# A change to a kernel

A Trainium2 kernel in raw Bass. Each change is traced through the code before it is run; then its result is given, and at the end why.

## The inputs

From the reference program:

~~~python
D_MODEL = 1024
BATCH = 1
SEQ = 1024
DEPTH = 2
DEC_BATCH = 8
DEC_SEQ = 4
PAST_LEN = 2048
PAGE_SIZE = 128
HEAD_DIM = 64
SSD_HEADS = 8
SSD_INNER = SSD_HEADS * HEAD_DIM
SSD_GROUPS = 2
SSD_STATE = 64
SSD_CONV_W = 4
SSD_CONV_DIM = SSD_INNER + 2 * SSD_GROUPS * SSD_STATE
SSD_CHUNK = 128
ATT_HEADS = 4
ATT_WIDTH = ATT_HEADS * HEAD_DIM
IDX_HEADS = 4
IDX_DIM = 64
TOPK_MAX = 256
Q_BLOCK = 128
ROPE_THETA = 10000.0
CC_GROUPS = 4
CC_WIDTH = CC_GROUPS * HEAD_DIM
CC_CONV_W = 31
MIX_WIDTH = SSD_INNER + ATT_WIDTH + CC_WIDTH
D_FF = 2816
FFN_CONV_W = 3
ALPHA = (2 * DEPTH) ** 0.25
BETA = (8 * DEPTH) ** -0.25
EPS = 1e-5
IN_SIZES = (SSD_INNER, SSD_CONV_DIM, SSD_HEADS,
            ATT_WIDTH, ATT_WIDTH, ATT_WIDTH,
            IDX_HEADS * IDX_DIM, IDX_DIM, IDX_HEADS,
            2 * CC_WIDTH)
D_IN = sum(IN_SIZES)
kernel_name = 'hybrid_ssd_dsa_conformer_decoder_step'
~~~

The reference program's inputs, by name, type and shape:

~~~text
x_prompt: float32 [1, 1024, 1024]
x_sample: float32 [8, 4, 1024]
cache_k: float32 [160, 2, 128, 4, 64]
cache_v: float32 [160, 2, 128, 4, 64]
cache_kidx: float32 [160, 2, 128, 64]
page_table: int32 [8, 16]
state_ssm: float32 [8, 2, 8, 64, 64]
state_ssd_conv: float32 [8, 2, 3, 768]
state_cc_conv: float32 [8, 2, 30, 256]
state_ffn_conv: float32 [8, 2, 2, 5632]
ln0_g: float32 [1024]
ln0_b: float32 [1024]
w_in: float32 [2, 1024, 2892]
ssd_conv_w: float32 [2, 4, 768]
ssd_conv_b: float32 [2, 768]
ssd_dt_bias: float32 [2, 8]
ssd_a_log: float32 [2, 8]
ssd_d: float32 [2, 8]
ssd_norm_g: float32 [2, 512]
cc_conv_w: float32 [2, 31, 256]
cc_conv_b: float32 [2, 256]
cc_ln_g: float32 [2, 256]
cc_ln_b: float32 [2, 256]
w_out: float32 [2, 1024, 1024]
ln1_g: float32 [2, 1024]
ln1_b: float32 [2, 1024]
ffn_w_up: float32 [2, 1024, 5632]
ffn_conv_w: float32 [2, 3, 5632]
ffn_conv_b: float32 [2, 5632]
ffn_w_down: float32 [2, 2816, 1024]
ln2_g: float32 [2, 1024]
ln2_b: float32 [2, 1024]
~~~

## The kernel

This version passes the check below. Parts that the changes do not touch are left out, as marked.

~~~python
from contextlib import ExitStack
import numpy as np
import concourse.bass as bass
from concourse import mybir
F32 = mybir.dt.float32
I32 = mybir.dt.int32
BF16 = mybir.dt.bfloat16
F16 = mybir.dt.float16
F32R = mybir.dt.float32r
ALU = mybir.AluOpType
ACT = mybir.ActivationFunctionType
AX = mybir.AxisListType
D_MODEL, SEQ, DEPTH, DEC_BATCH, DEC_SEQ, PAST_LEN, PAGE = 1024, 1024, 2, 8, 4, 2048, 128
# ... lines 14 to 23 left out
PAGES = PAST_LEN // PAGE
# ... lines 25 to 53 left out
for _n, _w in (("ident", P), ("causal", P), ("causalT", P), ("tri", P), ("rot", P), ("dup", P), ("rotdup", P), ("swap", P),
               ("causalT_s", NS), ("tri_s", NS), ("block_s", NS), ("newmask", NS), ("rep", P), ("quarter", P), ("qsel", 4), ("below", 7), ("surplus", 7), ("repT", NS),
               ("hsel", IDX_HEADS), ("bsel", DEC_BATCH), ("cos", TOK), ("sin", TOK)):
    CONSTS[_n] = (_c, _w)
# ... lines 58 to 60 left out
    h = width - 1
    return h, h + SEQ, h + DEC_SEQ, h + SEQ + DEC_BATCH * (h + DEC_SEQ)
SSD_H, SSD_S0, SSD_SEG, SSD_LEN = seg(SSD_W)
CC_H, CC_S0, CC_SEG, CC_LEN = seg(CC_W)
FFN_H, FFN_S0, FFN_SEG, FFN_LEN = seg(FFN_W)
SLOT = KT * P
NSLOT = 4
ROWS = DEC_BATCH * 16
JOBS = [("in", T_KI), ("in", T_QI), ("dup",), ("rotdup",), ("turn",), ("in", T_QI + 1), ("rot", T_QI), ("rot", T_QI + 1)]
N_IDX = len(JOBS)
IN_ORDER = [T_GATE, T_GLU, T_GATE + 1, T_GLU + 1] + list(range(T_XBC, T_GATE)) + list(range(T_Z, N_IN))
for _j in IN_ORDER:
    if _j == T_Q:
        JOBS.append(("mean", "cc"))
    if _j == T_Q + 1:
        JOBS.append(("var", "cc"))
    JOBS.append(("in", _j))
    if _j - 1 in (T_K, T_K + 1, T_Q, T_Q + 1):
        JOBS.append(("rot", _j - 1))
N_A = len(JOBS)
JOBS.append(("var", "rms"))
THIRDS, WHOLE = 3, 2
BY_THIRD = range(WHOLE, KT)
JOBS += [("out", _j) for _j in range(WHOLE)]
JOBS += [("third", _t, _j) for _t in range(THIRDS) for _j in BY_THIRD]
_up = 0
for _g in range(GROUPS):
    _end = min(2 * FG * (_g + 1) + 2, 2 * FF)
    JOBS += [("up", _i) for _i in range(_up, _end)] + [("down", _g, _j) for _j in range(KT)]
    _up = _end
JOB = {name: n for n, name in enumerate(JOBS)}
STREAM = DEC_BATCH * PAGES // 4
IDX_LOADS = STREAM // 4
KEPT_APART = (1, 2)
LOADS = [("in", _j) for _j in range(T_XBC)] + [("kidx", _g) for _g in range(IDX_LOADS) if _g not in KEPT_APART]
LOADS += [("in", _j) for _j in IN_ORDER]
QUADS = DEC_BATCH // 4
FRESH_TICKS = [2 * PAGES * (_quad + 1) + 2 for _quad in range(QUADS)]
LOADS += [(_k, _g) for _k in ("key", "value") for _g in range(STREAM)]
LOADS += [n for n in JOBS if n[0] in ("out", "up", "down")]
SLOTS, ARRIVED = {}, {}
_sum = [0] * NSLOT
for _n, _name in enumerate(LOADS):
    SLOTS[_name] = _n % NSLOT
    _sum[_n % NSLOT] += {"kidx": 256, "key": 64, "value": 64}.get(_name[0], 16)
    ARRIVED[_name] = _sum[_n % NSLOT]
SPLIT = [n for n in JOBS if n[0] in ("out", "up", "down")]
NORM_TILES = {"cc": 2, "rms": 4}
NORM_BASE = {"cc": 0, "rms": 2}
BLOCKS = [(i, h) for i in range(NCHUNK) for h in range(ATT_HEADS)]
TURNED_AT, WEIGHED_AT = 4, 7
def turns_of_pair(p):
    return range(max(3 * (p - TURNED_AT), 0), min(max(3 * (p - TURNED_AT) + 3, 0), 9))
def exps_of_pair(p):
    return range(max(4 * (p - TURNED_AT + 1), 0), min(max(4 * (p - TURNED_AT + 1) + 4, 0), 2 * QUARTERS + QUADS))
def values_of_pair(p):
    return range(max(3 * (p - WEIGHED_AT), 0), min(max(3 * (p - WEIGHED_AT) + 3, 0), STREAM))
SCORED = [(i, t, k, min(512, (i + 1) * P - k)) for i in range(2, NCHUNK) for t in range(2) for k in range(0, (i + 1) * P, 512)]
SCANNED = (3, 4, 5, 6, 7)
SCAN_SCALE = 2.0 ** 24
BITS_OF_JOB = {_j: 2 for _j in range(T_XBC, T_K + 1)}
BITS_OF_JOB[T_K + 1] = 1
LAST_BITS = T_K + 1
assert sum(BITS_OF_JOB.values()) == 31
CHUNKS = [(c * P, P) for c in range(NCHUNK)] + [(SEQ, NS)]
NORM_SKIP = {"cc": 0, "rms": 1}
NORM_ORDER = {"cc": 1, "rms": 2}
LN_FIRST = {"ln0": 0, "ln1": 0, "ln2": THIRDS}
IDX_SCALE, ATT_SCALE = HEAD ** -0.5, HEAD ** -0.5
WORK_SIZE = 25584
def build(nc, xT, w_in, w_out, w_up, w_down, vec, ln0, const, pages, cache_k, cache_v, cache_kidx,
          ssm_in, ssd_in, cc_in, ffn_in, yT, kT_out, v_out, ki_out, ssm_p, ssm_s, ssd_out, cc_out, ffn_out):
    ctx = ExitStack()
    with ctx:
        def sb(name, shape, dt=F32):
            return ctx.enter_context(nc.sbuf_tensor(name, shape, dt))
        def sem(name):
            return ctx.enter_context(nc.semaphore(name))
        def sb_twice(name, shape):
            with nc.sbuf_tensor(name, shape, F32) as plain:
                pass
            return plain, sb(name + "_parts", shape, F32R)
        X, X_PARTS = sb_twice("X", [P, KT, TOK])
        MIX, MIX_PARTS = sb_twice("MIX", [P, KT, TOK])
        VEC = sb("VEC", [P, NVEC])
        LN0 = sb("LN0", [P, 2 * KT])
        CONST = sb("CONST", [P, NCONST])
        PT = sb("PT", [1, DEC_BATCH * PAGES], I32)
        ONES = sb("ONES", [P, P])
# ... lines 150 to 152 left out
        RING, RING_PARTS = sb_twice("RING", [P, NSLOT, SLOT])
# ... lines 154 to 161 left out
        at = [0]
# ... lines 163 to 198 left out
        at[0] = xbc_at
# ... lines 200 to 202 left out
        at[0] = rest
        CC = view(2, CC_LEN)
        at[0] = qi_at
# ... lines 206 to 210 left out
        at[0] = rest
        RELU = view(SKEYS)
        at[0] = xbc_at
        half_stream = STREAM // 2
# ... lines 215 to 222 left out
        at[0] = VTOK_AT
        SCAN_ASIDE = [view((i + 1) * P // 2).bitcast(BF16) for i in SCANNED]
        assert at[0] <= VTOK_AT + (NCHUNK + 1) * 256
        at[0] = WORK_SIZE - 5 * len(SCANNED)
        SCAN_SUM, SCAN_LIMIT, SCAN_TRIED, SCAN_ONE, SCAN_NEXT = (view(len(SCANNED)) for _ in range(5))
        at[0] = qi_at
# ... lines 229 to 236 left out
        at[0] = rest
# ... lines 238 to 245 left out
        at[0] = xbc_at
# ... lines 247 to 253 left out
        at[0] = qi_at
# ... lines 255 to 257 left out
        at[0] = 0
# ... lines 259 to 266 left out
        HID = view(NHID, TOK)
        at[0] = hid_at
        HIDL = view(NHID, TOK, parts=True)
        at[0] = WORK_SIZE - 10 * THIRD
        ln_at = at[0]
        TOTAL, SQUARES, SUMSQ, RSTD = view(THIRDS, THIRD), view(2, THIRD), view(2, THIRD), view(THIRDS, THIRD)
        at[0] = ln_at + THIRDS * THIRD
        FOUR_SQUARES = view(4, THIRD)
        at[0] = u_at
        n_by_third = len(BY_THIRD)
        WOUT_HIGH = view(n_by_third, SLOT, parts=True)
        wout_at = at[0]
        WOUT = view(n_by_third, SLOT)
        at[0] = wout_at
        WOUT_LOW = view(n_by_third, SLOT, parts=True)
        assert at[0] <= ln_at
        def ring(name):
            return RING[:, SLOTS[name], :]
        def cache_page(name):
            return ring(name)[:, 0:1024].rearrange("p (j n) -> p j n", j=4)
        const_loaded, set_up, cleared, engines_done, acked = (sem(n) for n in (
            "const_loaded", "set_up", "cleared", "engines_done", "acked"))
        x_loaded, vector_first_step = [sem(f"x_loaded{t}") for t in range(THIRDS)], sem("vector_first_step")
        stage_done = sem("stage_done")
        full = [sem("bank_set_full0"), sem("bank_set_full1")]
        free = [sem("bank_set_free0"), sem("bank_set_free1")]
        loaded = [sem(f"slot_loaded{s}") for s in range(NSLOT)]
        vec_loaded, hist_loaded, stored = sem("vec_loaded"), sem("hist_loaded"), sem("stored")
        vector_step, scalar_step, pool_step = sem("vector_step"), sem("scalar_step"), sem("pool_step")
        hist_set, saved, conv_done, silu_done, cc_ready = (sem(n) for n in (
            "history_set", "states_saved", "conv_done", "silu_done", "cc_ready"))
        cc_convolved = sem("cc_convolved")
        ranked, scan_tried, scan_counted, scan_found, scan_next = (sem(n) for n in (
            "ranked", "scan_tried", "scan_counted", "scan_found", "scan_next"))
        soft_v, soft_a = sem("softplus_by_vector"), sem("softplus_by_scalar")
        ln_ready, ln_sq, ln_used, ln_std, ln_mul, ln_out = (sem(n) for n in (
            "norm_ready", "norm_squared", "norm_squares_used", "norm_rstd", "norm_scaled", "norm_out"))
        tot = {n: sem("third_" + n) for n in ("sum", "mean", "centred", "squared", "taken", "var", "rstd", "inverse",
                                              "scaled", "out")}
        idx_full, idx_relu, idx_added = sem("index_products"), sem("index_relu"), sem("index_added")
        tr_full, tr_used = sem("pages_turned"), sem("pages_used")
        tr_copied = [sem("even_pages_copied"), sem("odd_pages_copied")]
        kidx_apart = [sem("index_pages_loaded1"), sem("index_pages_loaded2")]
        v_used = sem("values_used")
        ssm_loaded = sem("ssm_loaded")
        k_turned, k_copied, k_used, k_fresh, k_kept = (sem(n) for n in (
            "keys_turned", "keys_copied", "keys_used", "fresh_keys_scored", "key_scores_kept"))
        ssd = {n: sem("ssd_" + n) for n in ("da", "cum", "seg", "ws", "turned", "taken", "scores", "sums", "decay",
                                            "weighed", "y", "h", "state", "masked", "first_group")}
        att = {n: sem("att_" + n) for n in ("scores", "inverted", "masked", "exp", "normed", "turned", "copied", "out",
                                            "out_read")}
        smp = {n: sem("sample_" + n) for n in ("swap", "q", "w", "wmat", "products", "relu", "scores", "kq", "repq",
                                               "chosen", "added", "max", "exp", "turned", "copied", "weighed", "outs",
                                               "out")}
        wout_loaded = [sem(f"w_out_loaded{j}") for j in BY_THIRD]
        first_low, wout_high, wout_low = sem("first_weights_low"), sem("w_out_high"), sem("w_out_low")
        w_high, w_low, in_high, in_low, hid_high, hid_low = (sem(n) for n in (
            "weights_high", "weights_low", "input_high", "input_low", "hidden_high", "hidden_low"))
        u_hist, u_conv, gate_done, hid_done, ffn_saved = (sem(n) for n in (
            "up_history", "up_convolved", "gate_done", "hidden_done", "ffn_state_saved"))
        layer_sems = range(stage_done.num, ffn_saved.num + 1)
        block = ctx.enter_context(nc.Block())
        def index_pages(g):
            return WHIGH_PLAIN[:, KEPT_APART.index(g), :] if g in KEPT_APART else ring(("kidx", g))
        def load_index_pages(eng, layer, g, first, n):
            dst = index_pages(g)
            done = kidx_apart[KEPT_APART.index(g)] if g in KEPT_APART else loaded[SLOTS[("kidx", g)]]
            for j in range(first, first + n):
                page = eng.value_load(PT[0:1, 16 * g + j:16 * g + j + 1], min_val=0, max_val=cache_k.shape[0] - 1)
                eng.dma_start(dst[:, j * HEAD:(j + 1) * HEAD], cache_kidx[page, layer, :, :]).then_inc(done, 16)
        def load_pages(eng, layer, name, pages_of_group):
            kind, g = name
            cache = {"key": cache_k, "value": cache_v}[kind]
            w = 256
            for j in pages_of_group:
                at_page = (4 * (g // PAGES) + j) * PAGES + g % PAGES
                page = eng.value_load(PT[0:1, at_page:at_page + 1], min_val=0, max_val=cache_k.shape[0] - 1)
                eng.dma_start(RING[:, SLOTS[name], j * w:(j + 1) * w], cache[page, layer, :, :]
                              ).then_inc(loaded[SLOTS[name]], 16)
        class Steps:
            def __init__(self, eng, s):
                self.eng, self.sem, self.n = eng, s, 0
            def mark(self, ins):
                ins.then_inc(self.sem, 1)
                self.n += 1
                return self.n
            def wait(self, mark):
                self.eng.wait_ge(self.sem, mark)
            def then_wait(self, ins):
                ins.then_inc(self.sem, 1)
                self.n += 1
                self.eng.wait_ge(self.sem, self.n)
        class Stages:
            def __init__(self, eng):
                self.eng, self.n = eng, 0
            def end(self):
                self.n += 1
                self.eng.drain().then_inc(stage_done, 1)
                self.eng.wait_ge(stage_done, 4 * self.n)
        def between_layers(eng):
            eng.drain().then_inc(engines_done, 1)
            eng.wait_ge(cleared, 1)
            eng.drain().then_inc(acked, 1)
        def key_bank(k):
            return bank((6, 2)[k % 2])
        def bank(b, n=512, rows=slice(0, P)):
            return PS[rows, 512 * b:512 * b + n]
        def job_psum(n, w=TOK, rows=slice(0, P), first=0):
            b = 3 * (n % 2) * 512 + first
            return PS[rows, b:b + w]
        def thirds(n):
            b = 3 * (n % 2) * 512
            return PS[:, b:b + 3 * 512].rearrange("p (a b) -> p a b", a=3)[:, :, 0:THIRD]
        def in_thirds(a):
            return a.rearrange("p (a b) -> p a b", a=3)
        def split_width(name):
            return min(FG, FF - name[1] * FG) if name[0] == "down" else KT
        def low_part(eng, m, done):
            w = split_width(SPLIT[m]) * P
            eng.wait_ge(w_high, m + 1)
            raw = ring(SPLIT[m])[:, 0:w]
            low = RING_PARTS[:, SLOTS[SPLIT[m]], 0:w]
            eng.tensor_tensor(low, raw, WHIGH[:, m % 2, 0:w].bitcast(F32), ALU.subtract).then_inc(done, 1)
        def await_full(eng, n):
            eng.wait_ge(full[n % 2], n // 2 + 1)
        def await_freed(eng, n):
            eng.wait_ge(free[n % 2], n // 2 + 1)
# ... lines 394 to 416 left out
        def _(sp):
# ... lines 418 to 422 left out
            with sp.Fori(0, DEPTH) as layer:
# ... lines 424 to 431 left out
                sp.sem_clear(cleared)
                def store(dst, src):
                    sp.dma_start(dst, src).then_inc(stored, 16)
                sp.dma_start(VEC[:, :], vec[layer, :, :]).then_inc(vec_loaded, 16)
                sp.dma_start(SSDH[:, :, :], ssd_in[layer, :, :, :]).then_inc(hist_loaded, 16)
                sp.dma_start(CCH[:, :, :], cc_in[layer, :, :, :]).then_inc(hist_loaded, 16)
                for n, name in enumerate(LOADS):
                    kind, slot = name[0], n % NSLOT
                    if name == ("kidx", 6):
                        sp.wait_ge(stage_done, 4 * 1)
                        store(ki_out[layer, :, :], KID[0:HEAD, :])
                    elif name == ("key", NSLOT):
                        sp.wait_ge(saved, 8)
                        store(ssd_out[layer, :, :, :], SSDO[:, :, :])
                        store(cc_out[layer, :, :, :], CCO[:, :, :])
                        sp.wait_ge(stage_done, 4 * 3)
                        sp.dma_start(HS[:, :, :, :], ssm_in[layer, :, :, :, :]).then_inc(ssm_loaded, 16)
                        for t in range(2):
                            store(kT_out[layer, t, :, :], KTL[:, t, :])
                        store(v_out[layer, 0:P, 0:NCHUNK, :], VTOK[:, 0:NCHUNK, :])
                        store(v_out[layer, 0:NS, NCHUNK, :], VTOK[0:NS, NCHUNK, :])
                    elif name == ("value", NSLOT):
                        sp.wait_ge(ssd["state"], NCHUNK)
                        store(ssm_p[layer, :, :, :], HP[:, :, :])
                        sp.wait_ge(ssd["state"], NCHUNK + 1)
                        store(ssm_s[layer, :, :, :, :], HS[:, :, :, :])
                    if name == ("up", NSLOT - WHOLE):
                        sp.wait_ge(stage_done, 4 * 5)
                        for i, j in enumerate(BY_THIRD):
                            sp.dma_start(WOUT[:, i, :], w_out[layer, j, :, :]).then_inc(wout_loaded[i], 16)
                        sp.dma_start(FFO[:, :, FFN_H:], ffn_in[layer, :, :, :]).then_inc(hist_loaded, 16)
                    if n >= NSLOT:
                        old = LOADS[n - NSLOT]
                        if old[0] in ("in", "out", "up", "down"):
                            await_full(sp, JOB[old])
                        elif old[0] == "value":
                            sp.wait_ge(v_used, old[1] + 1)
                        elif old[0] == "key":
                            sp.wait_ge(k_used, old[1] + 1)
                        else:
                            sp.wait_ge(tr_full, 4 * old[1] + 4)
# ... lines 473 to 479 stand in the diff
                        sp.dma_start(RING[:, slot, 0:KT * P], w_out[layer, name[1], :, :]).then_inc(loaded[slot], 16)
                    elif kind == "up":
                        sp.dma_start(RING[:, slot, 0:KT * P], w_up[layer, name[1], :, :]).then_inc(loaded[slot], 16)
                    else:
                        first, w = name[1] * FG * P, split_width(name) * P
                        sp.dma_start(RING[:, slot, 0:w], w_down[layer, name[2], :, first:first + w]
                                     ).then_inc(loaded[slot], 16)
                sp.wait_ge(ffn_saved, 2 * FF)
                store(ffn_out[layer, :, :, :], FFO[:, :, :])
                for t in range(THIRDS - 1):
                    sp.wait_ge(tot["out"], KT * (LN_FIRST["ln2"] + t + 1))
                    store(third_of(yT, t), third_of(X[:, :, :], t))
                sp.wait_ge(stored, 16 * 12)
                sp.wait_ge(stage_done, 4 * 6)
            store(third_of(yT, THIRDS - 1), third_of(X[:, :, :], THIRDS - 1))
            sp.wait_ge(stored, 16 * 13)
        @block.gpsimd
        def _(pool):
            pool.memset(ONES[:, :], 1.0)
            for n, t in MEAN.items():
                pool.memset(t[:, :], 1.0 / n)
            pool.memset(EPSC[:, :], EPS)
            pool.drain().then_inc(set_up, 1)
            pool.wait_ge(const_loaded, 48)
            with pool.Fori(0, DEPTH) as layer:
                between_layers(pool)
                stage = Stages(pool)
                stage.end()
                pool.memset(QIS_WMAT, 0.0).then_inc(pool_step, 1)
                pool.wait_ge(stored, 16 * 1)
                stage.end()
                pool.wait_ge(hist_loaded, 32)
                for t in range(6):
                    pool.memset(XBC[:, t, 0:SSD_H], 0.0)
                    pool.tensor_copy(samples(XBC[:, t, SSD_S0:], SSD_SEG, 0, SSD_H), by_sample(SSDH[:, t, :], SSD_H))
                for t in range(2):
                    pool.memset(CC[:, t, 0:CC_H], 0.0)
                    pool.tensor_copy(samples(CC[:, t, CC_S0:], CC_SEG, 0, CC_H), by_sample(CCH[:, t, :], CC_H))
                pool.drain().then_inc(hist_set, 1)
                pool.memset(SCAN_ONE.bitcast(I32), 1)
                for t in range(2):
                    await_freed(pool, JOB[("in", T_GLU + t)])
                    pool.tensor_copy(CCO[:, t, 0:CC_H], CC[:, t, SEQ:SEQ + CC_H])
                    pool.tensor_copy(by_sample(CCO[:, t, CC_H:], CC_H),
                                     samples(CC[:, t, CC_S0:], CC_SEG, DEC_SEQ, CC_H)).then_inc(saved, 1)
                for t in range(6):
                    await_freed(pool, JOB[("in", T_XBC + t)])
                    pool.tensor_copy(SSDO[:, t, 0:SSD_H], XBC[:, t, SEQ:SEQ + SSD_H])
                    pool.tensor_copy(by_sample(SSDO[:, t, SSD_H:], SSD_H),
                                     samples(XBC[:, t, SSD_S0:], SSD_SEG, DEC_SEQ, SSD_H)).then_inc(saved, 1)
                pool.drain()
                pool.wait_ge(scan_found, 1)
                pool.tensor_tensor(SCAN_NEXT.bitcast(I32), FOUND.bitcast(I32)[:, SCANNED[0] - 2:SCANNED[-1] - 1],
                                   SCAN_ONE.bitcast(I32), ALU.add).then_inc(scan_next, 1)
                pool.wait_ge(stored, 16 * 3)
                stage.end()
                pool.memset(KQ[:, :, :, :], 0.0).then_inc(pool_step, 1)
                pool.tensor_copy(IDENT16, c("ident"))
                pool.tensor_copy(CAUSAL16, c("causalT"))
                pool.tensor_copy(CAUSAL16_S[0:NS, :], c("causalT_s", NS))
                pool.memset(HP[:, :, :], 0.0).then_inc(pool_step, 1)
                stage.end()
                pool.memset(REPQ[:, :, :], 0.0).then_inc(pool_step, 1)
                for n, (i, h) in enumerate(BLOCKS):
                    pool.wait_ge(att["inverted"], n + 1)
                    s = SC[n % 4][:, 0:(i + 1) * P]
                    pool.tensor_scalar(s, s, RSUM[:, n:n + 1], 1.0, ALU.mult, ALU.mult).then_inc(att["normed"], 1)
                stage.end()
                for m in range(WHOLE, WHOLE + 2):
                    low_part(pool, m, w_low)
                await_full(pool, JOB[("third", THIRDS - 1, KT - 1)])
                for b in range(2):
                    pool.memset(U[:, b, 0:FFN_H], 0.0)
                pool.wait_ge(hist_loaded, 48)
                def set_history(i):
                    if i >= 2:
                        pool.wait_ge(u_conv, i - 1)
                        pool.wait_ge(ffn_saved, i - 1)
                    pool.tensor_copy(samples(U[:, i % 2, FFN_S0:], FFN_SEG, 0, FFN_H),
                                     by_sample(FFO[:, i, FFN_H:], FFN_H)).then_inc(u_hist, 1)
                set_history(0)
                for m in range(WHOLE, len(SPLIT)):
                    name = SPLIT[m]
                    if name[0] == "up":
                        i = name[1]
                        if i + 1 < 2 * FF:
                            set_history(i + 1)
                        await_freed(pool, JOB[name])
                        pool.tensor_copy(FFO[:, i, 0:FFN_H], U[:, i % 2, SEQ:SEQ + FFN_H])
                        pool.tensor_copy(by_sample(FFO[:, i, FFN_H:], FFN_H),
                                         samples(U[:, i % 2, FFN_S0:], FFN_SEG, DEC_SEQ, FFN_H)).then_inc(ffn_saved, 1)
                    if m + 2 < len(SPLIT):
                        low_part(pool, m + 2, w_low)
                    if name[0] == "up" and i % 2:
                        t = i // 2
                        b = t % NHID
                        pool.wait_ge(hid_high, t + 1)
                        pool.tensor_tensor(HIDL[:, b, :], HID[:, b, :], HIDH[:, b, :].bitcast(F32), ALU.subtract).then_inc(hid_low, 1)
                pool.wait_ge(ffn_saved, 2 * FF)
                stage.end()
        @block.tensor
        def _(pe):
            def product(n, stationary, moving, k_tiles):
                if n >= 2:
                    await_freed(pe, n - 2)
                for first, w in COLS:
# ... lines 586 to 589 left out
            def split_product(m, moving, await_moving=None):
# ... lines 591 to 594 left out
                for k in range(tiles):
                    if await_moving is not None:
                        await_moving(k)
                    w = slice(k * P, (k + 1) * P)
                    wh, wl = WHIGH[:, m % 2, w], RING_PARTS[:, SLOTS[name], w]
# ... lines 600 to 605 left out
            def split_third(n, dst, wh, wl, moving, t, await_moving=None):
                await_freed(pe, n - 2)
                for k in range(KT):
                    if await_moving is not None:
# ... lines 610 to 635 left out
            def weights(name):
                pe.wait_ge(loaded[SLOTS[name]], ARRIVED[name])
# ... lines 638 to 659 left out
            with pe.Fori(0, DEPTH) as layer:
                between_layers(pe)
                stage = Stages(pe)
                def project(n):
# ... lines 664 to 667 left out
                    elif name[0] == "in":
# ... lines 669 to 676 left out
                    elif name == ("mean", "cc"):
                        norm_mean("cc")
                    elif name == ("var", "cc"):
                        norm_var("cc")
                    elif name[0] in ("dup", "rotdup"):
                        await_freed(pe, JOB[("in", T_KI)])
                        product(n, lambda k: c(name[0], HEAD), lambda k: T0[0:HEAD, :], 1)
                    elif name[0] == "turn":
# ... lines 685 to 704 left out
                def turn_index(g):
                    whole, quarter = divmod(g, 4)
                    if quarter == 0:
                        if whole in KEPT_APART:
                            pe.wait_ge(kidx_apart[KEPT_APART.index(whole)], 256)
                        else:
                            pe.wait_ge(loaded[SLOTS[("kidx", whole)]], ARRIVED[("kidx", whole)])
# ... lines 712 to 718 left out
                for n, (i, t, k, w) in enumerate(SCORED):
                    if n >= 2:
                        pe.wait_ge(idx_relu, n - 1)
                    for odd in range(2):
                        r = slice(HEAD * odd, HEAD * odd + HEAD)
                        mm = pe.matmul(bank(2 * (n % 2) + odd, w), QI[r, t, i * P:(i + 1) * P], KID[r, k:k + w],
                                       start=True, stop=True)
                    mm.then_inc(idx_full, 1)
                    turn_index(n)
                pe.wait_ge(smp["q"], 1)
                pe.wait_ge(idx_relu, len(SCORED))
                turned = len(SCORED)
                for g in range(STREAM):
                    while turned < STREAM and (turned - len(SCORED)) * STREAM <= g * (STREAM - len(SCORED)):
                        turn_index(turned)
                        turned += 1
                    b, q = divmod(g, PAGES // 4)
                    pe.wait_ge(tr_copied[g % 2], g // 2 + 1)
                    for odd in range(2):
                        r = slice(HEAD * odd, HEAD * odd + HEAD)
                        mm = pe.matmul(bank(q // 2 * 2 + odd)[:, (q % 2) * 256:(q % 2) * 256 + 256],
                                       QIS[r, b * P:(b + 1) * P], KXT[g // half_stream][r, g % half_stream, :],
                                       start=b == 0 and q % 2 == 0, stop=b == DEC_BATCH - 1, skip_group_check=True)
                    mm.then_inc(tr_used, 1)
                for b in range(DEC_BATCH):
                    mm = pe.matmul(bank(4, NS), QIS[0:HEAD, b * P:(b + 1) * P], KID[0:HEAD, SEQ:TOK],
                                   start=b == 0, stop=b == DEC_BATCH - 1)
                mm.then_inc(smp["products"], 1)
                pe.wait_ge(smp["relu"], 1)
                pe.wait_ge(smp["wmat"], 1)
                for q in range(QUARTERS):
                    pe.matmul(bank(0, QKEYS), WMAT[:, q, :], RELU[:, q * QKEYS:(q + 1) * QKEYS],
                              start=q == 0, stop=q == QUARTERS - 1)
                mm = pe.matmul(bank(1, NS), WMAT[:, QUARTERS - 1, :], RELU[:, PAST_LEN:], start=True, stop=True)
                mm.then_inc(smp["scores"], 1)
                stage.end()
                for n in range(N_IDX, N_A):
                    project(n)
                stage.end()
                def turn_keys(k):
                    g, half = divmod(k, 2)
                    name = ("key", g)
                    if half == 0:
                        pe.wait_ge(loaded[SLOTS[name]], ARRIVED[name])
                    if k >= 2:
                        pe.wait_ge(k_copied, k - 1)
                    if k % 8 == 1:
                        pe.wait_ge(ssd["decay"], k // 8 + 1)
                    for j in (2 * half, 2 * half + 1):
                        for t in range(2):
                            mm = pe.transpose(key_bank(k)[:, (j % 2 * 2 + t) * P:(j % 2 * 2 + t + 1) * P],
                                              cache_page(name)[:, j, t * P:(t + 1) * P], c("ident"))
                    mm.then_inc(k_turned, 1)
                def score_keys(g):
                    quad, page = divmod(g, PAGES)
                    pe.wait_ge(k_copied, 2 * g + 2)
                    if g and page % 4 == 0:
                        pe.wait_ge(k_kept, 5 * quad + page // 4)
                    for t in range(2):
                        for j in range(4):
                            mm = pe.matmul(bank(7, 512, slice(32 * j, 32 * j + 32))[:, page % 4 * P:(page % 4 + 1) * P],
                                           KQ[:, 4 * quad + j, t, :], cache_page(("key", g))[:, j, t * P:(t + 1) * P],
                                           start=page % 4 == 0 and t == 0, stop=t == 1, skip_group_check=True)
                    mm.then_inc(k_used, 1)
                def score_fresh(quad):
                    pe.wait_ge(k_kept, 5 * quad + 4)
                    for t in range(2):
                        for j in range(4):
                            mm = pe.matmul(bank(7, NS, slice(32 * j, 32 * j + 32)), KQ[:, 4 * quad + j, t, :],
                                           KTL[:, t, SEQ:TOK], start=t == 0, stop=t == 1, skip_group_check=True)
                    mm.then_inc(k_fresh, 1)
                def key_tick(k):
                    if k < 2 * STREAM:
                        turn_keys(k)
                    if k % 2 and 1 <= k // 2 <= STREAM:
                        score_keys(k // 2 - 1)
                    if k in FRESH_TICKS:
                        score_fresh(FRESH_TICKS.index(k))
                def key_ticks(ch):
                    for k in range(8 * ch, min(8 * ch + 8, FRESH_TICKS[-1] + 1)):
                        key_tick(k)
                pe.wait_ge(ssd["da"], 1)
                pe.wait_ge(smp["kq"], 1)
                da = DA[:, 0:NCHUNK, :].rearrange("p c h -> p (c h)")
                pe.matmul(bank(1, 64), c("tri"), da, start=True, stop=True)
                pe.matmul(bank(1)[:, 64:128], ONES[:, :], da, start=True, stop=True)
                pe.matmul(bank(1, 512, slice(0, NS))[:, 128:136], c("tri_s", NS), DA[0:NS, NCHUNK, :], start=True, stop=True)
                pe.matmul(bank(1, 512, slice(0, NS))[:, 136:144], c("block_s", NS), DA[0:NS, NCHUNK, :], start=True, stop=True
                          ).then_inc(ssd["cum"], 1)
                def open_chunk(ch):
                    first, L = CHUNKS[ch]
                    cols, rows, last = slice(first, first + L), slice(0, L), ch == NCHUNK
                    if ch:
                        pe.wait_ge(k_copied, min(8 * ch, 2 * STREAM))
# ... lines 813 to 959 left out
                def weigh_values(g):
                    quad, page = divmod(g, PAGES)
                    name = ("value", g)
                    pe.wait_ge(loaded[SLOTS[name]], ARRIVED[name])
# ... lines 964 to 1014 left out
                def up_third(u, t):
                    name, n = ("up", u), JOB[("up", u)]
                    pe.wait_ge(w_low, u + 1)
                    mm = split_third(n, thirds(n)[:, t, :], WHIGH[:, (WHOLE + u) % 2, :], RING_PARTS[:, SLOTS[name], :], normed, t,
# ... lines 1019 to 1043 left out
        def _(act):
            def copy(dst, src):
                return act.activation(dst, src, ACT.Copy)
            def high_part(m):
# ... lines 1048 to 1050 left out
                act.wait_ge(loaded[SLOTS[name]], ARRIVED[name])
# ... lines 1052 to 1065 left out
            def ln_squares(name, t, ks):
                q = LN_FIRST[name] + t
                for k in ks:
                    act.wait_ge(tot["centred"], KT * q + k + 1)
                    if name == "ln1":
                        used = {0: 7 * q - 1, 1: 7 * q, 2: 7 * q + 1}.get(k, 7 * q + max(k - 2, 1))
# ... lines 1072 to 1084 left out
            def ln_out_parts(name, t, ks, gcol, bcol, params, high=None):
                q = LN_FIRST[name] + t
                for k in ks:
                    act.wait_ge(tot["scaled"], KT * q + k + 1)
                    src, bias, scale = ln_src(name, k, t), params[:, bcol + k:bcol + k + 1], params[:, gcol + k:gcol + k + 1]
                    if high is not None:
# ... lines 1091 to 1100 left out
            def norm(name, func, gcol, bcol, dst, params=VEC):
# ... lines 1102 to 1109 left out
                for k in range(tiles):
                    act.wait_ge(ln_mul, base + k + 1)
                    bias = 0.0 if bcol is None else params[:, bcol + k:bcol + k + 1]
# ... lines 1113 to 1117 left out
            with act.Fori(0, DEPTH) as layer:
# ... lines 1119 to 1130 left out
                def project(n):
# ... lines 1132 to 1140 left out
                    elif name == ("var", "cc"):
# ... lines 1142 to 1151 left out
                    elif j in (T_GATE, T_GATE + 1):
                        act.wait_ge(hist_set, 1)
                        act.activation(MIX[:, 6 + j - T_GATE, :], job_psum(n), ACT.Sigmoid).then_inc(f, 1)
                    elif T_Z <= j < T_K:
# ... lines 1156 to 1170 left out
                for n in range(N_IDX):
                    if n in (0, 2):
                        load_index_pages(act, layer, KEPT_APART[n // 2], 0, 16)
# ... lines 1174 to 1182 left out
                    act.activation(RELU[:, (n % 2) * SEQ:(n % 2) * SEQ + 2 * 512].rearrange("p (o k) -> p o k", o=2)[:, :, 0:w],
                                   bank(2 * (n % 2), 2 * 512).rearrange("p (o k) -> p o k", o=2)[:, :, 0:w],
                                   ACT.Relu, scale=IDX_SCALE).then_inc(idx_relu, 1)
                    if n % 2:
                        copy_turned_index(n)
                for g in range(len(SCORED) + 1, STREAM, 2):
                    copy_turned_index(g)
                act.wait_ge(smp["products"], 1)
                act.wait_ge(idx_added, len(SCORED))
                for half in range(2):
                    act.activation(
                        RELU[:, half * SEQ:(half + 1) * SEQ].rearrange("p (a o t) -> p a o t", o=2, t=P),
                        bank(2 * half, SEQ).rearrange("p (o a t) -> p a o t", o=2, t=P), ACT.Relu, scale=IDX_SCALE)
                act.activation(RELU[:, PAST_LEN:], bank(4, NS), ACT.Relu, scale=IDX_SCALE).then_inc(smp["relu"], 1)
                stage.end()
                scanned_bits = 0
                for n in range(N_IDX, N_A):
                    project(n)
                    for _ in range(BITS_OF_JOB.get(JOBS[n][-1], 0) if JOBS[n][0] == "in" else 0):
                        if scanned_bits == 0:
                            act.wait_ge(ranked, 1)
                        scanned_bits += 1
                        act.wait_ge(scan_tried, scanned_bits)
                        for s, i in enumerate(SCANNED):
                            w = (i + 1) * P
                            ins = act.activation(SCAN_ASIDE[s][:, 0:w], SEL[:, SEL_AT[i]:SEL_AT[i] + w], ACT.Sign,
                                                 bias=SCAN_TRIED[:, s:s + 1], scale=SCAN_SCALE,
                                                 accum_out=SCAN_SUM[:, s:s + 1])
                        ins.then_inc(scan_counted, 1)
                stage.end()
                def copy_keys(k):
                    g, half = divmod(k, 2)
                    act.wait_ge(k_turned, k + 1)
                    copy(ring(("key", g))[:, half * 512:(half + 1) * 512], key_bank(k)).then_inc(k_copied, 1)
                def key_tick(k):
                    if k < 2 * STREAM:
                        copy_keys(k)
                    g = k // 2 - 1
                    if k % 2 and g >= 0 and (g + 1) % 4 == 0 and g < STREAM:
                        quad, q = divmod(g // 4, QUARTERS)
                        act.wait_ge(k_used, g + 1)
                        copy(PAST[quad][:, q * QKEYS:(q + 1) * QKEYS], bank(7)).then_inc(k_kept, 1)
# ... lines 1225 to 1234 stand in the diff
                for ch, (first, L) in enumerate(CHUNKS):
                    rows = slice(0, L)
                    act.wait_ge(ssd["sums"], ch + 1)
                    if ch:
                        act.wait_ge(ssd["y"], ch)
                        act.wait_ge(ssd["state"], ch)
                    for h in range(SSD_HEADS):
                        act.activation(DEC[rows, h, 0:L], bank(2 + h // 4, 512, rows)[:, (h % 4) * P:(h % 4) * P + L],
                                       ACT.Exp, bias=NCUM[rows, ch, h:h + 1])
                    act.activation(E2[:, :, 0:L], bank(4).rearrange("p (j t) -> p j t", t=P)[:, :, 0:L],
                                   ACT.Exp).then_inc(ssd["decay"], 1)
                    for k in range(8 * ch, min(8 * ch + 8, FRESH_TICKS[-1] + 1)):
                        key_tick(k)
                norm("rms", ACT.Copy, V_RMSG, None, MIX[:, 0:4, :])
                stage.end()
                def exp(n):
                    i, h = BLOCKS[n]
                    keys = (i + 1) * P
                    act.wait_ge(att["masked"], n + 1)
                    act.activation(SC[n % 4][:, 0:keys], SC[n % 4][:, 0:keys], ACT.Exp, bias=NMAX[:, n:n + 1], scale=-1.0,
                                   accum_out=RSUM[:, n:n + 1]).then_inc(att["exp"], 1)
                def copy_turned(n):
                    i, h = BLOCKS[n]
                    keys = (i + 1) * P
                    act.wait_ge(att["turned"], n + 1)
                    if n >= 4:
                        act.wait_ge(att["out"], n // 2 - 1)
                    copy(PROBT[:, h, 0:keys], bank(4, keys)).then_inc(att["copied"], 1)
                def exp_sample(m):
                    if m == 0:
                        act.wait_ge(smp["max"], 1)
                    if m < 2 * QUARTERS:
                        quad, q = divmod(m, QUARTERS)
                        part, total = PAST[quad][:, q * QKEYS:(q + 1) * QKEYS], SSUMS[:, quad, q:q + 1]
                    else:
                        quad = m - 2 * QUARTERS
                        part, total = FRESH[:, quad, :], SSUMS[:, quad, QUARTERS:]
                    act.activation(part, part, ACT.Exp, bias=SMAX[:, quad:quad + 1], accum_out=total).then_inc(smp["exp"], 1)
                def copy_sample(m):
                    act.wait_ge(smp["turned"], m + 1)
                    if m == 0:
                        act.wait_ge(stored, 16 * 9)
# ... lines 1277 to 1284 left out
                for g in range(NSLOT):
                    load_pages(act, layer, ("value", g), (3,))
                for p in range(len(BLOCKS) // 2 + 1):
# ... lines 1288 to 1297 left out
                    for g in values_of_pair(p):
                        if g + NSLOT < STREAM:
                            act.wait_ge(v_used, g + 1)
                            load_pages(act, layer, ("value", g + NSLOT), (3,))
# ... lines 1302 to 1349 left out
        def _(dve):
# ... lines 1351 to 1402 left out
            with dve.Fori(0, DEPTH) as layer:
# ... lines 1404 to 1407 left out
                def convolve_by_taps(acc, src, taps, col, done):
# ... lines 1409 to 1416 left out
                    ins.then_inc(done, 1)
# ... lines 1418 to 1428 left out
                def spend(us, steps):
                    while us > 0 and steps:
                        spent = next(steps[0], None)
                        if spent is None:
# ... lines 1433 to 1440 left out
                def project(n):
                    name = JOBS[n]
                    if name == ("mean", "cc"):
                        while aside and aside[0] is not chosen:
                            spend(1, aside)
                        norm_centre("cc")
                    elif name == ("var", "cc"):
                        norm("cc")
                    elif name == ("in", T_KI):
# ... lines 1450 to 1464 left out
                    elif name[0] == "dup":
                        await_full(dve, n)
                        dve.tensor_tensor(KID, job_psum(n), c("cos"), ALU.mult).then_inc(free[n % 2], 1)
                    elif name[0] == "rotdup":
# ... lines 1469 to 1473 left out
                    elif name[0] == "turn":
# ... lines 1475 to 1482 left out
                    elif name[0] == "rot":
# ... lines 1484 to 1488 left out
                    elif T_XBC <= name[1] < T_GATE:
# ... lines 1490 to 1495 left out
                    elif T_GLU <= name[1] < T_Z:
# ... lines 1497 to 1507 left out
                    elif name[1] >= T_V:
# ... lines 1509 to 1560 left out
                for g in range(len(SCORED), STREAM, 2):
# ... lines 1562 to 1566 left out
                def choose():
# ... lines 1568 to 1583 left out
                    def count_all(op, limits, sets=sets):
                        def limit(j):
                            return 0.0 if limits is None else limits[:, j:j + 1]
# ... lines 1587 to 1669 left out
                def search(j):
                    for _ in range(BITS_OF_JOB.get(j, 0)):
# ... lines 1672 to 1831 left out
                dve.wait_ge(v_used, STREAM)
# ... lines 1833 to 1916 left out
                for m in range(WHOLE, len(SPLIT)):
# ... lines 1918 to 1938 left out
                    else:
# ... lines 1940 to 1948 left out
                        if g == GROUPS - 1:
# ... lines 1950 to 1953 left out
                            elif j:
# ... lines 1955 to 1962 left out
        at, w = CONSTS[name]
# ... lines 1964 to 2012 left out
def kernel(**inputs):
# ... lines 2014 to 2024 left out
    for l in range(DEPTH):
# ... lines 2026 to 2028 left out
        def per_tile(name, perm=None):
            x = _channels(a[name][l])
            x = x if perm is None else x[..., perm]
# ... lines 2032 to 2043 left out
    def state(name, perm=None):
        s = _channels(a[name])
        s = s if perm is None else s[..., perm]
# ... lines 2047 to 2066 left out
    args = [nc.dram_tensor(n, x.shape, mybir.dt.from_np(x.dtype), kind="ExternalInput").ap() for n, x in arrays.items()]
    args += [nc.dram_tensor(n, s, F32, kind="ExternalOutput").ap() for n, s in outs.items()]
# ... lines 2069 to 2081 left out
    def conv_of(x, h, perm=None):
        x = x.reshape(DEPTH, P, x.shape[2], 1 + DEC_BATCH, h)
        if perm is not None:
# ... lines 2085 to 2095 left out
~~~

## The check

Each version is built for the chip and then run in the instruction-level simulator with its race detector on. The run must end, and the outputs must be finite and agree with the reference within bounds. A version can fail by a data race, a semaphore race, a deadlock, NaN or inf, wrong values, a read of memory that it has not written, or a refusal by the build. The simulator fills memory that was never written with NaN and refuses most reads of bytes that still belong to an earlier tile. The race detector takes semaphore waits and drains, with what follows from them, as order. Queue order serves between TensorE's matmuls and transposes, except in the row-tile case below; on another engine it does not order a compute instruction's write after an earlier compute instruction's read, whatever the distance. It also counts as data races, when nothing orders them, two engines on one PSUM bank and 32-partition quadrant, reads included; two matmuls from different row tiles of one tiling mode into one bank and quadrant; and two Pool instructions in which different Q7 cores both read or both write the same 16 partitions, the cores being counted from each operand's start partition. A wait on an engine's compute instruction covers its earlier compute instructions. Most reads of SBUF or PSUM bytes last written under another tensor's name are refused, padding included.

## Change 1, to the kernel above

~~~diff
--- before.py
+++ after.py
@@ -473,7 +473,7 @@
                     if kind == "kidx":
                         load_index_pages(sp, layer, name[1], 0, 16)
                     elif kind in ("key", "value"):
-                        load_pages(sp, layer, name, (0, 1, 2, 3) if kind == "key" and name[1] < NSLOT else (0, 1, 2))
+                        load_pages(sp, layer, name, (0, 1, 2, 3) if kind == "key" else (0, 1, 2))
                     elif kind == "in":
                         sp.dma_start(RING[:, slot, 0:KT * P], w_in[layer, name[1], :, :]).then_inc(loaded[slot], 16)
                     elif kind == "out":
@@ -1225,10 +1225,6 @@
                     if k in FRESH_TICKS:
                         act.wait_ge(k_fresh, FRESH_TICKS.index(k) + 1)
                         copy(FRESH[:, FRESH_TICKS.index(k), :], bank(7, NS)).then_inc(k_kept, 1)
-                    ahead = k // 2 + 2
-                    if k % 2 and NSLOT <= ahead < STREAM:
-                        act.wait_ge(k_used, ahead - NSLOT + 1)
-                        load_pages(act, layer, ("key", ahead), (3,))
                 act.wait_ge(ssd["seg"], 1)
                 act.activation(WS[:, 0:NCHUNK, :], WS[:, 0:NCHUNK, :], ACT.Exp)
                 act.activation(WS[0:NS, NCHUNK, :], WS[0:NS, NCHUNK, :], ACT.Exp).then_inc(ssd["ws"], 1)
~~~

### Trace

1. The diff, hunk by hunk.
   - Hunk 1, sync queue: `load_pages(sp, ...)` for a key group g >= NSLOT now loads pages 0 to 3 instead of 0 to 2. It touches the RING slot of ("key", g), columns 768 to 1023, and `loaded[slot]`. Value groups keep (0, 1, 2).
   - Hunk 2, scalar queue: `key_tick` loses `ahead`, a wait on `k_used`, and the load of page 3 for groups 4 to STREAM-1.

2. Count of groups. PAGES = 2048 // 128 = 16 and STREAM = 8 * 16 // 4 = 32. The removed code ran for odd k with ahead = k // 2 + 2 in 4..31, so k = 5, 7, ..., 59. FRESH_TICKS = [34, 66], and ticks reach 66, so every one of 28 groups was issued once. The new sync calls add page 3 for g = 4..31, also 28. No page is lost or doubled.

3. Semaphore totals. `ARRIVED` adds 64 for each key and value. Key g now receives 4 * 16 = 64 from sync alone; the old form gave 48 + 16. `turn_keys` waits `loaded[SLOTS[name]] >= ARRIVED[name]`, and the sum is unchanged. Values still receive 48 from sync and 16 from the scalar queue through `load_pages(act, layer, ("value", g), (3,))`.

4. Does the sync queue wait for the slot before page 3? For n >= NSLOT, `old = LOADS[n - NSLOT]`; for key 4, old is key 0, so `sp.wait_ge(k_used, 1)`. The removed wait was `k_used >= ahead - NSLOT + 1`: for ahead = 4, also 1. For key 31 both are 28. The wait precedes all four DMAs. `k_used` is attached to the last matmul of `score_keys`, which reads the copied keys of all four j; `score_keys` itself follows `k_copied`, and the copies follow `k_turned`. Earlier readers and writers of the slot are thus covered.

5. Do two groups share increments on one slot's semaphore in flight? Key 4's DMAs start after `k_used >= 1`, which follows the tensor engine's wait for key 0's full ARRIVED sum. All earlier increments on that slot have landed by then. With one issuer the four DMAs still increment one semaphore, but only the full sum is waited for.

6. Can the sync queue now stall the tensor engine? Before key 4 sync does `sp.wait_ge(saved, 8)`, stores, and `sp.wait_ge(stage_done, 4 * 3)`, all as before. Third stage end occurs before the key stage ends, since the tensor engine's `stage.end()` after `project` precedes `turn_keys`; whether the third count is that one depends on printed ends: tensor has the index end, the project end, and unseen earlier ones. Pool prints three ends before `pool.memset(KQ...)`. The wait is unchanged, and pages 0 to 2 of key 4 already depended on it, so no new edge arises from it.

7. First, middle and last trips. Scoring key 0 occurs at tick 3 on the tensor engine; key 4 is turned at tick 8, so its load waits only on ticks up to 3. Key 16 needs k_used 13, scored at tick 27, and turns at tick 32. Key 31 needs k_used 28, scored at tick 57, and turns at 62. No cycle. Scalar loses a wait only, which cannot block it.

8. Did the removed wait order anything else on the scalar queue? At tick k it implied k_used >= k // 2 - 1, hence group k // 2 - 2 scored. Next `copy_keys(k + 1)` writes `ring(("key", g))` after `k_turned >= k + 2`. That wait covers the transposes of page half, and the slot's arrival. At half 0 it writes columns 0 to 511, and the transposes of half 0 read exactly j = 0, 1, the same columns. The other direction, PSUM banks 6 and 2: copying reads after the turn. `copy(PAST...)` has `k_used >= g + 1`, `copy(FRESH...)` has `k_fresh`. Each stands on its own wait.

9. Value group loads on the scalar queue: `for g in range(NSLOT): load_pages(act, ..., ("value", g), (3,))` overwrite slots of keys 28 to 31. Is their order dependent on the removed wait? The removed wait reached only k_used 28. The scalar's last `copy(PAST)` at tick 65 waits `k_used >= 32`, on g = 31, which precedes and covers keys 28 to 31. That closes the overwrite.

10. Value registers and queue shape: `eng.value_load(PT[...])` was already run on sync for pages 0 to 2 and for key 0 to 3 page 3, with PT visible there. Destination 256 floats wide at j = 3 is 768..1023, within SLOT, as `cache_page` reads. HWDGE on sync is legal, and the Trainium skill's DMA page says issuers share the same 16 engines, so only issue time moves.

11. Weighing. Counts, slot waits and values hand-over all hold. Riskiest is sync's page 3 write into the reused key slot, closed by `sp.wait_ge(k_used, old[1] + 1)`. The forecast is that the version passes, probably slower in issue.

Verdict before the run: it passes the check (chance of passing: 95 in 100).

### Result

The version passed the check. It also gave the right result on a Trainium2 chip.

## Why change 1 passed

A near version failed with a semaphore race:

~~~text
SemaphoreRace: Pool (I-6188) drains, which waits for semaphore $165 key_pages_by_pool1 to reach 448, the software DGE's count for the DMAs it queued on it, but the semaphore is at 224 after being decremented or cleared without a dma_reset: on hardware Pool is still waiting (dma_reset the semaphore before clearing it).
~~~

From that version to this one (the hunks that bear on the fault; one other is left out):

~~~diff
--- before.py
+++ after.py
@@ -310,5 +310,4 @@
         v_used = sem("values_used")
         ssm_loaded = sem("ssm_loaded")
-        key_pages_by_pool = [sem(f"key_pages_by_pool{s}") for s in range(NSLOT)]
         k_turned, k_copied, k_used, k_fresh, k_kept = (sem(n) for n in (
             "keys_turned", "keys_copied", "keys_used", "fresh_keys_scored", "key_scores_kept"))
@@ -336,5 +335,5 @@
                 page = eng.value_load(PT[0:1, 16 * g + j:16 * g + j + 1], min_val=0, max_val=cache_k.shape[0] - 1)
                 eng.dma_start(dst[:, j * HEAD:(j + 1) * HEAD], cache_kidx[page, layer, :, :]).then_inc(done, 16)
-        def load_pages(eng, layer, name, pages_of_group, done=None):
+        def load_pages(eng, layer, name, pages_of_group):
             kind, g = name
             cache = {"key": cache_k, "value": cache_v}[kind]
@@ -344,5 +343,5 @@
                 page = eng.value_load(PT[0:1, at_page:at_page + 1], min_val=0, max_val=cache_k.shape[0] - 1)
                 eng.dma_start(RING[:, SLOTS[name], j * w:(j + 1) * w], cache[page, layer, :, :]
-                              ).then_inc(loaded[SLOTS[name]] if done is None else done, 16)
+                              ).then_inc(loaded[SLOTS[name]], 16)
         class Steps:
             def __init__(self, eng, s):
@@ -475,5 +474,5 @@
                         load_index_pages(sp, layer, name[1], 0, 16)
                     elif kind in ("key", "value"):
-                        load_pages(sp, layer, name, (0, 1, 2, 3) if kind == "key" and name[1] < NSLOT else (0, 1) if kind == "key" else (0, 1, 2))
+                        load_pages(sp, layer, name, (0, 1, 2, 3) if kind == "key" else (0, 1, 2))
                     elif kind == "in":
                         sp.dma_start(RING[:, slot, 0:KT * P], w_in[layer, name[1], :, :]).then_inc(loaded[slot], 16)
@@ -540,7 +539,4 @@
                 pool.tensor_copy(CAUSAL16_S[0:NS, :], c("causalT_s", NS))
                 pool.memset(HP[:, :, :], 0.0).then_inc(pool_step, 1)
-                for g in range(NSLOT, STREAM):
-                    pool.wait_ge(k_used, g - NSLOT + 1)
-                    load_pages(pool, layer, ("key", g), (2, 3), key_pages_by_pool[SLOTS[("key", g)]])
                 stage.end()
                 pool.memset(REPQ[:, :, :], 0.0).then_inc(pool_step, 1)
@@ -765,6 +761,4 @@
                     if half == 0:
                         pe.wait_ge(loaded[SLOTS[name]], ARRIVED[name])
-                    elif g >= NSLOT:
-                        pe.wait_ge(key_pages_by_pool[SLOTS[name]], 32 * (g // NSLOT))
                     if k >= 2:
                         pe.wait_ge(k_copied, k - 1)
~~~

The riskiest place is page 3 of a key group landing in a RING slot whose old keys are still being read. On the sync queue `sp.wait_ge(k_used, old[1] + 1)` stands before every DMA of the group, and for key 4 to key 31 it asks for 1 to 28, the same values as the removed scalar wait. The count also holds: sync now issues four DMAs of 16, which make the 64 that `ARRIVED` adds, and `turn_keys` waits for the full sum.

The near version issued pages 2 and 3 from Pool on `key_pages_by_pool`. Per slot that is seven groups of two DMAs, 7 * 2 * 16 = 224. The message says Pool's drain waits for 448, the software DGE's count, while the semaphore stands at 224 after being decremented or cleared without a `dma_reset`. Likely the drain is one in the second layer: 448 is two layers' worth, and the code between layers clears semaphores in lines left out. The rule comes from the message. This version drops those Pool DMAs, and its key loads go out on the sync queue, so no software-DGE count for them is left behind.

The trace in hindsight. Steps 3 and 4 decided it: 4 * 16 = 64 per key, and the slot wait ahead of all four DMAs. Step 9's closure also holds: k_used 32 at tick 65 precedes the value loads. The recounts agree: 28 groups, k_used 13 for key 16, 28 for key 31. Step 6 left the numbering of stage ends open because lines are left out; the pass settles that sync does not stall there in the simulator. The trace did not consider clearing between layers, which is likely where the near version's fault arose; moving the loads to sync adds no Pool DMA.

To carry over. When DMAs move to another issuing queue, recount the semaphore sum per slot and check that the new queue waits for the slot's last reader. If the new queue is Pool's, also check how its DMA semaphores are cleared between loop trips.
